# A change to a kernel

A Trainium2 kernel in Tile for eight cores. Each change is traced through the code before it is run; then its result is given, and at the end why.

## The inputs

From the reference program:

~~~python
D_MODEL = 1024
BATCH = 1
SEQ = 1024
DEPTH = 1
CONV_DIM = D_MODEL
CONV_KERNEL = 31
SSM_EXPAND = 2
SSM_DIM = SSM_EXPAND * D_MODEL
SSM_HEAD_DIM = 64
SSM_HEADS = SSM_DIM // SSM_HEAD_DIM
SSM_GROUPS = 4
SSM_STATE = 128
SSM_CONV = 4
SSM_CHUNK = 128
SSM_BC = 2 * SSM_GROUPS * SSM_STATE
FFN_DIM = 2816
FFN_CONV = 3
DN_ALPHA = (2 * DEPTH) ** 0.25
DN_BETA = (8 * DEPTH) ** -0.25
LN_EPS = 1e-5
RMS_EPS = 1e-5
IN_SIZES = (2 * CONV_DIM, SSM_DIM, SSM_DIM + SSM_BC, SSM_HEADS, D_MODEL, D_MODEL)
IN_DIM = sum(IN_SIZES)
kernel_name = "hybrid_conformer_ssd_deepnorm"
~~~

The reference program's inputs, by name, type and shape, before any split over the cores:

~~~text
x: bfloat16 [1, 1024, 1024]
ln_in_g: bfloat16 [1024]
ln_in_b: bfloat16 [1024]
w_in: bfloat16 [1, 1024, 9248]
conv_dw_w: bfloat16 [1, 31, 1024]
conv_dw_b: bfloat16 [1, 1024]
conv_ln_g: bfloat16 [1, 1024]
conv_ln_b: bfloat16 [1, 1024]
w_conv_out: bfloat16 [1, 1024, 1024]
ssm_conv_w: bfloat16 [1, 4, 3072]
ssm_conv_b: bfloat16 [1, 3072]
ssm_dt_bias: bfloat16 [1, 32]
ssm_a_log: bfloat16 [1, 32]
ssm_d: bfloat16 [1, 32]
ssm_norm_w: bfloat16 [1, 2048]
w_ssm_out: bfloat16 [1, 2048, 1024]
w_o: bfloat16 [1, 1024, 1024]
ln1_g: bfloat16 [1, 1024]
ln1_b: bfloat16 [1, 1024]
w_ffn_up: bfloat16 [1, 1024, 5632]
ffn_dw_w: bfloat16 [1, 3, 5632]
ffn_dw_b: bfloat16 [1, 5632]
w_ffn_down: bfloat16 [1, 2816, 1024]
ln2_g: bfloat16 [1, 1024]
ln2_b: bfloat16 [1, 1024]
~~~

## The kernel

This version passes the check below. Parts that the changes do not touch are left out, as marked.

~~~python
import contextlib
import concourse.bass as bass
import concourse.tile as tile
from concourse import mybir
from concourse.replica_groups import get_cc_xor_peer_info
from concourse.libnrt import PhysicalAddress, get_dma_mask_from_physical, logical_to_physical_core_id
BF = mybir.dt.bfloat16
F32 = mybir.dt.float32
ACT = mybir.ActivationFunctionType
OP = mybir.AluOpType
ALL8 = ("core_a", "core_b", "hbm")
ALPHA = 2.0 ** 0.25
EPS = 1e-5
def input_shard_spec():
    return {
        "x": (None, ALL8, None),
        "conv_dw_w": (None, None, ALL8),
        "conv_dw_b": (None, ALL8),
        "ssm_dt_bias": (None, ALL8),
        "ssm_a_log": (None, ALL8),
        "ssm_d": (None, ALL8),
    }
def kernel(tc, ins, outs):
    nc = tc.nc
    ins = {k: v[tuple([slice(None)] * len(v.shape))] for k, v in ins.items()}
    out = outs[0]
    groups = [list(range(8))]
    pid = nc.partition_id()
    es = contextlib.ExitStack()
    with es:
        cst = es.enter_context(tc.sbuf_pool(name="cst", bufs=1))
        wp = es.enter_context(tc.sbuf_pool(name="wp", bufs=1))
        big = es.enter_context(tc.sbuf_pool(name="big", bufs=1))
        wk = es.enter_context(tc.sbuf_pool(name="wk", bufs=2))
        psA = es.enter_context(tc.psum_pool(name="psA", bufs=2))
        psV = es.enter_context(tc.psum_pool(name="psV", bufs=2))
        psB = es.enter_context(tc.psum_pool(name="psB", bufs=2))
        psC = es.enter_context(tc.psum_pool(name="psC", bufs=2))
        def sync_after(ins_, tgt):
            tc.add_manual_dep(ins_.ins, tgt.ins.name,
                              mybir.DependencyInfo(mybir.DependencyClass.Sync, mybir.DependencyReason.DATA),
                              reason="order")
        def mm(*a, **k):
            return tc.keep_in_program_order(nc.tensor.matmul(*a, **k))
        keep = tc.keep_in_program_order
        def tp(*a):
            return tc.keep_in_program_order(nc.tensor.transpose(*a))
        xo = cst.tile([128, 1024], BF, name="xo")
        for q in range(2):
            (nc.sync, nc.scalar)[q].dma_start(out=xo[:, q * 512:(q + 1) * 512], in_=ins["x"][0][:, q * 512:(q + 1) * 512])
        rowL = cst.tile([16, 128], BF, name="rowL")
        for q, nm in enumerate(("ln_in_g", "ln_in_b")):
            tc.keep_in_program_order((nc.sync, nc.scalar)[q].dma_start(out=rowL[q * 8:q * 8 + 8, :], in_=ins[nm].rearrange("(k p) -> k p", p=128)))
        ones = cst.tile([128, 128], BF, name="ones")
        nc.vector.memset(ones[:], 1.0)
        ident = cst.tile([128, 128], BF, name="ident")
        pair = cst.tile([128, 128], F32, name="pair")
        nc.vector.memset(pair[:], 0.0)
        ule = cst.tile([128, 128], BF, name="ule")
        ggt = cst.tile([128, 128], BF, name="ggt")
        nc.gpsimd.affine_select(out=ident[:], in_=ones[:], pattern=[[-1, 128]], compare_op=OP.is_equal,
                                fill=0.0, base=0, channel_multiplier=1)
        nc.gpsimd.affine_select(out=ule[:], in_=ones[:], pattern=[[1, 128]], compare_op=OP.is_ge,
                                fill=0.0, base=0, channel_multiplier=-1)
        nc.gpsimd.affine_select(out=ggt[:], in_=ones[:], pattern=[[-1, 128]], compare_op=OP.is_gt,
                                fill=0.0, base=0, channel_multiplier=1)
        zer = cst.tile([128, 512], BF, name="zer")
        nc.vector.memset(zer[:], 0.0)
        mhalf = cst.tile([128, 8], F32, name="mhalf")
        nc.vector.memset(mhalf[:], -0.5)
        def rows(name, parts, width):
            return cst.tile([parts, width], BF, name=name)
        def vecs(name, src, blocks, nrow):
            v = cst.tile([128, len(blocks), nrow], F32, name=name)
            pt = psB.tile([128, len(blocks), nrow], BF, name="pt_" + name, tag="pb")
            for b, (o, m) in enumerate(blocks):
                tp(pt[:m, b, :], src[:, o:o + m], ident[:nrow, :nrow])
            if all(m == 128 for _, m in blocks):
                nc.vector.tensor_copy(v[:], pt[:])
            else:
                for b, (o, m) in enumerate(blocks):
                    nc.vector.tensor_copy(v[:m, b], pt[:m, b])
            return v
        dtb = cst.tile([128, 4], BF, name="dtb")
        alg = cst.tile([128, 4], BF, name="alg")
        tc.keep_in_program_order(nc.scalar.dma_start(out=dtb[:], in_=ins["ssm_dt_bias"][0].partition_broadcast(128)))
        tc.keep_in_program_order(nc.scalar.dma_start(out=alg[:], in_=ins["ssm_a_log"][0].partition_broadcast(128)))
        rowC = rows("rowC", 33, 128)
        nc.vector.memset(rowC[:], 0.0)
        nc.scalar.dma_start(out=rowC[0:31, :], in_=ins["conv_dw_w"][0])
        nc.scalar.dma_start(out=rowC[32:33, :], in_=ins["conv_dw_b"])
        gB = (pid // 2) * 128
        w_in = ins["w_in"][0].rearrange("(k p) c -> p k c", p=128)
        wdt = wp.tile([128, 8, 4], BF, name="wdt")
        wall = wp.tile([128, 8 * 1280], BF, name="wall", tag="slW")
        wpos = [0]
        def ldw(off, n, after=None):
            t = wall[:, wpos[0]:wpos[0] + 8 * n].rearrange("p (k c) -> p k c", k=8)
            wpos[0] += 8 * n
            d_ = nc.sync.dma_start(out=t, in_=w_in[:, :, bass.ds(off, n)])
            if after is not None:
                sync_after(d_, after)
            return t
        oBC = gB + (pid % 2) * 512
        wX = [ldw(pid * 256 + 4096, 128)]
        wBC = ldw(oBC + 6144, 128)
        rowS = rows("rowS", 5, 384)
        scw = ins["ssm_conv_w"][0]
        scb = ins["ssm_conv_b"]
        for r_, n_, v_ in ((0, 4, scw), (4, 1, scb)):
            nc.sync.dma_start(out=rowS[r_:r_ + n_, 0:256], in_=v_[:, bass.ds(pid * 256, 256)])
            nc.sync.dma_start(out=rowS[r_:r_ + n_, 256:384], in_=v_[:, bass.ds(oBC + 2048, 128)])
        nc.sync.dma_start(out=wdt[:], in_=w_in[:, :, bass.ds(pid * 4 + 7168, 4)])
        sA = big.tile([128, 24, 128], BF, name="sA", tag="xA")
        rA = big.tile([128, 24, 128], BF, name="rA", tag="xB")
        sV, sG = sA[:, 0:8], sA[:, 8:24].rearrange("p (S i) f -> p S i f", i=2)
        rV, rG = rA[:, 0:8], rA[:, 8:24].rearrange("p (S i) f -> p S i f", i=2)
        sB = big.tile([128, 8, 2, 128], BF, name="sB")
        rB = big.tile([128, 8, 2, 128], BF, name="rB")
        KORD = [(0, 4), (1, 5), (2, 6), (3, 7)]
        KPOS = {k: (pi, kk) for pi, ks in enumerate(KORD) for kk, k in enumerate(ks)}
        sT = big.tile([128, 4, 2, 128], BF, name="sT", tag="xH")
        rT = wp.tile([128, 4, 8, 2, 128], BF, name="rT", tag="slH")
        def hT(k, a, b):
            pi, kk = KPOS[k]
            return rT[:, pi, a:b, kk, :]
        def open_cc(sems, shared):
            es2 = contextlib.ExitStack()
            cc = es2.enter_context(tc.collective(replica_groups=groups, sems=sems, shared_outs=shared))
            return es2, cc
        def exchange(cc, q, dst, src, **kw):
            cc.remote_dma_broadcast_einops(dst, src, remote_sem=cc.sems[q], **kw)
            cc.wait_inc(cc.sems[q], 16, acquire=[dst])
            return cc.last_trigger
        bcT = big.tile([128, 2, 1024], BF, name="bcT", tag="slK")
        cx1, cc = open_cc(8, [rT[:], rA[:], rB[:], bcT[:]])
        mv = cst.tile([128, 3, 2], F32, name="mv")
        ve = cst.tile([128, 3], F32, name="ve")
        rstd = cst.tile([128, 3], F32, name="rstd")
        nmr = cst.tile([128, 3], F32, name="nmr")
        def ln_halves(src, i, dst, act=True):
            st = wk.tile([128, 2, 6], F32, name="bnst", bufs=4)
            for q in range(2):
                nc.vector.bn_stats(out=st[:, q], in_=src[q])
            nc.vector.bn_aggr(out=mv[:, i], in_=st[:].rearrange("p a b -> p (a b)"))
            nc.vector.tensor_scalar(ve[:, i:i + 1], mv[:, i, 1:2], EPS, None, OP.add)
            nc.gpsimd.tensor_tensor(rstd[:, i:i + 1], ve[:, i:i + 1], mhalf[:, 0:1], OP.pow)
            nc.vector.scalar_tensor_tensor(nmr[:, i:i + 1], mv[:, i, 0:1], -1.0, rstd[:, i:i + 1], OP.mult, OP.mult)
            if act:
                nc.scalar.activation(dst[:, 0:512], src[0], ACT.Identity, bias=nmr[:, i:i + 1], scale=rstd[:, i:i + 1])
            else:
                nc.vector.tensor_scalar(dst[:, 0:512], src[0], rstd[:, i:i + 1], nmr[:, i:i + 1], OP.mult, OP.add)
            nc.vector.tensor_scalar(dst[:, 512:1024], src[1], rstd[:, i:i + 1], nmr[:, i:i + 1], OP.mult, OP.add)
        def gather_T(src, dst, ring, q0, g_, b_):
            pth = [psB.tile([128, 4, 128], BF, name=f"pt_h{q}", tag="pb") for q in range(2)]
            for k in (0, 4, 1, 5, 2, 6, 3, 7):
                tp(pth[k // 4][:, k % 4], src[:, k * 128:(k + 1) * 128], ident[:])
            for pi in range(4):
                nc.scalar.activation(dst[:, pi, 0], pth[0][:, pi], ACT.Identity, bias=b_(pi), scale=g_(pi))
                nc.vector.tensor_scalar(dst[:, pi, 1], pth[1][:, pi], g_(pi + 4), b_(pi + 4), OP.mult, OP.add)
                last_ = exchange(cc, q0 + pi, ring[:, pi], dst[:, pi], repeat="R p k f -> S p R k f")
            return last_
        def busy(n):
            pw_ = psC.tile([128, 512], F32, name="pwarm", tag="pc")
            for _ in range(n):
                mm(pw_[:], ones[:], zer[:], start=True, stop=True)
        busy(8)
        xn = big.tile([128, 1024], BF, name="xn")
        vL = vecs("vL", rowL, [(0, 128)], 16)
        e32 = cst.tile([128, 32], BF, name="e32")
# ... lines 171 to 173 left out
        ln_halves([xo[:, 0:512], xo[:, 512:1024]], 0, xn, act=False)
        lastT = gather_T(xn, sT, rT, 0, lambda k: vL[:, 0, k:k + 1], lambda k: vL[:, 0, 8 + k:9 + k])
        def late(eng=None, **kw):
            sync_after((eng or nc.sync).dma_start(**kw), lastT)
        wX.append(ldw(pid * 256 + 4224, 128, lastT))
        wG = ldw(pid * 128 + 1024, 128, lastT)
        wA = ldw(pid * 128, 128, lastT)
        dsk = cst.tile([128, 4], BF, name="dsk")
        late(nc.gpsimd, out=dsk[:], in_=ins["ssm_d"][0].partition_broadcast(128))
        rowM = rows("rowM", 48, 128)
        RM = {}
        r = 0
        for nm, n in (("conv_ln_g", 8), ("conv_ln_b", 8), ("ssm_norm_w", 16), ("ln1_g", 8), ("ln1_b", 8)):
# ... lines 187 to 194 left out
        wsv = ins["w_ssm_out"][0].rearrange("(k p) c -> p k c", p=128)
        wso = [None, wp.tile([128, 8, 1024], BF, name="wso1", tag="slB")]
        wco = wp.tile([128, 8, 1024], BF, name="wco", tag="slC")
        busy(6)
        psw = psB.tile([128, 3, 2, 2], F32, name="psw", tag="pb")
        psb = psB.tile([128, 8], F32, name="psb", tag="pb")
# ... lines 201 to 209 left out
        vB = cst.tile([128, 4], F32, name="vB")
        nc.vector.tensor_copy(vB[:], psb[:, 0:4])
        e64 = cst.tile([128, 64], BF, name="e64")
        for g in range(2):
            nc.vector.tensor_copy(e64[g * 64:g * 64 + 64, :], ident[g * 64:g * 64 + 64, g * 64:g * 64 + 64])
        vSb = cst.tile([128, 12], BF, name="vSb")
        nc.vector.tensor_copy(vSb[:], psw[:].rearrange("p q j g -> p (q j g)"))
        dsw = wp.tile([128, 12, 64], BF, name="dsw")
        nc.vector.tensor_tensor(dsw[:], e64[:].unsqueeze(1).to_broadcast([128, 12, 64]),
                                vSb[:].unsqueeze(2).to_broadcast([128, 12, 64]), OP.mult)
        pcw = psB.tile([128, 4, 8], F32, name="pcw", tag="pb")
# ... lines 221 to 224 left out
        vCb = cst.tile([128, 32], BF, name="vCb")
        nc.vector.tensor_copy(vCb[:], pcw[:].rearrange("p g k -> p (g k)"))
        dcw = wp.tile([128, 32, 32], BF, name="dcw")
        nc.vector.tensor_tensor(dcw[:], e32[:].unsqueeze(1).to_broadcast([128, 32, 32]),
                                vCb[:].unsqueeze(2).to_broadcast([128, 32, 32]), OP.mult)
        def proj(w, c0, half, between=None):
            ps = psA.tile([128, 512], F32, name="ps", tag="pa")
            for k in range(8):
                mm(ps[:], w[:, k, c0:c0 + 128], hT(k, half * 4, half * 4 + 4), start=(k == 0), stop=(k == 7))
                if between is not None:
                    next(between, None)
            return ps
        def h8(ap):
            return ap.rearrange("p (a b) -> p a b", b=64)
        def hs8(half):
            return slice(half * 64, half * 64 + 64)
        rawt = big.tile([128, 3, 1028], BF, name="rawt", tag="slI")
        raw = [rawt[:, q] for q in range(3)]
        cvd = [big.tile([128, 1024], BF, name=f"cvd{q}") for q in range(4)]
# ... lines 244 to 246 left out
        RsT = wp.tile([128, 3, 2, 1026], BF, name="RsT", tag="slA")
        Rs = [RsT[:, q] for q in range(3)]
        def stack2(q):
            for g in range(2):
                for s_ in range(2):
                    d_ = (nc.sync, nc.gpsimd)[s_].dma_start(out=Rs[q][s_ * 64:s_ * 64 + 64, g, :], in_=raw[q][g * 64:g * 64 + 64, s_:s_ + 1026])
            return d_
        def stack(dst, src, n, engs):
            for g in range(4):
                for s_ in range(4):
                    engs[s_ % 2].dma_start(out=dst[s_ * 32:s_ * 32 + 32, g, 0:n], in_=src[g * 32:g * 32 + 32, s_:s_ + n])
        def evac_raw(q, half, ps, act=False):
            dst = raw[q][:, 3 + half * 512:3 + half * 512 + 512]
            if act:
                return nc.scalar.copy(dst, ps[:])
            return nc.vector.tensor_copy(dst, ps[:])
        eal = cst.tile([128, 4], F32, name="eal")
        nc.scalar.activation(eal[:], alg[:], ACT.Exp)
        psr = {}
        for q in (2, 0):
            for half in range(2):
                pool, tg = ((psV, "pv"), (psA, "pa"))[q // 2]
                psr[q, half] = pool.tile([128, 512], F32, name="psr", tag=tg)
        pdt = psB.tile([128, 8, 4], F32, name="pdt", tag="pb")
        mm(pdt[:].rearrange("p a b -> p (a b)"), ones[:], zer[:, 0:32], start=True, stop=False, skip_group_check=True)
        for pi, ks in enumerate(KORD):
            for c in range(8):
                for k in ks:
                    mm(pdt[:, c], hT(k, c, c + 1).rearrange("p a f -> p (a f)"), wdt[:, k], start=False, stop=(pi == 3 and k == ks[1]),
                       skip_group_check=True)
            for q in (2, 0):
                for half in range(2):
                    for k in ks:
                        mm(psr[q, half][:], (wBC if q == 2 else wX[0])[:, k, :], hT(k, half * 4, half * 4 + 4),
                           start=(pi == 0 and k == ks[0]), stop=(pi == 3 and k == ks[1]), skip_group_check=True)
        dtr = cst.tile([128, 8, 4], F32, name="dtr")
        dt = cst.tile([128, 8, 4], F32, name="dt")
        t1 = cst.tile([128, 8, 4], F32, name="dt_t1")
        abf = cst.tile([128, 8, 4], BF, name="abf")
        nc.vector.tensor_tensor(dtr[:], pdt[:], dtb[:].unsqueeze(1).to_broadcast([128, 8, 4]), OP.add)
        nc.vector.scalar_tensor_tensor(t1[:], dtr[:], -1.0, dtr[:], OP.mult, OP.max)
        nc.scalar.activation(t1[:], t1[:], ACT.Exp, scale=-1.0)
        nc.scalar.activation(t1[:], t1[:], ACT.Ln, bias=1.0)
        for q in (2, 0):
            for half in range(2):
                e_ = evac_raw(q, half, psr[q, half], act=(half == 1))
                if half == 0:
                    tc.keep_in_program_order(e_)
            stack2(q)
        nc.vector.scalar_tensor_tensor(dt[:], dtr[:], 0.0, t1[:], OP.max, OP.add)
        nc.vector.scalar_tensor_tensor(abf[:], dt[:], -1.0, eal[:].unsqueeze(1).to_broadcast([128, 8, 4]), OP.mult, OP.mult)
        evac_raw(1, 0, proj(wX[1], 0, 0))
        pds = psB.tile([128, 2, 32], F32, name="pds", tag="pb")
        mm(pds[:, 0], ggt[:], abf[:].rearrange("p a b -> p (a b)"), start=True, stop=True)
        mm(pds[:, 1], ones[:], abf[:].rearrange("p a b -> p (a b)"), start=True, stop=True)
        dse = cst.tile([128, 2, 32], F32, name="dse")
        nc.scalar.activation(dse[:], pds[:], ACT.Exp)
        dsx = cst.tile([128, 8, 4], F32, name="dsx")
        nc.vector.tensor_tensor(dsx[:], dt[:], dse[:, 0].rearrange("p (a b) -> p a b", b=4), OP.mult)
        EE = big.tile([128, 2, 8, 512], BF, name="EE", tag="slE")
        E, EA = EE[:, 0], EE[:, 1]
        def decays():
            for c in range(8):
                ar = wk.tile([128, 4, 128], BF, name="ar", tag="wA", bufs=4)
                nc.vector.tensor_tensor(ar[:], ule[:].unsqueeze(1).to_broadcast([128, 4, 128]),
                                        abf[:, c].unsqueeze(2).to_broadcast([128, 4, 128]), OP.mult)
                for (L, D) in ((ggt, E), (ones, EA)):
                    if c == 0 and D is EA:
                        continue
                    pe = psC.tile([128, 512], F32, name="pe", tag="pc")
                    mm(pe[:], L[:], ar[:].rearrange("p a b -> p (a b)"), start=True, stop=True)
                    nc.scalar.activation(D[:, c], pe[:], ACT.Exp)
                    yield
        def taps4(q, half):
            ps = psV.tile([128, 512], F32, name="psv", tag="pv")
            for j in range(2):
                for g in range(2):
                    mm(ps[g * 64:g * 64 + 64, :], dsw[:, q * 4 + j * 2 + g], Rs[q][:, g, half * 512 + 2 * j:half * 512 + 2 * j + 512],
                       start=(j == 0), stop=(j == 1), skip_group_check=True)
            return ps
        def conv4(q):
            for half in range(2):
                ps = taps4(q, half)
                nc.scalar.activation(cvd[q][:, half * 512:half * 512 + 512], ps[:], ACT.Silu, bias=vB[:, q:q + 1])
        bcp = big.tile([128, 1024], BF, name="bcp", tag="slN")
        def swap_bc():
            for half in range(2):
                ps = taps4(2, half)
                nc.vector.tensor_scalar(bcp[:, half * 512:half * 512 + 512], ps[:], vB[:, 2:3], None, OP.add)
            for arm in tc.SwitchCoreId([mybir.EngineType.Pool], n=256):
                pa = arm.pa
                peer = get_cc_xor_peer_info(arm.logical, 1, node_id_4=arm.node_id_4)
                slot = bcT[:, arm.logical % 2]
                me_ = get_dma_mask_from_physical(pa.phys, pa.phys)
                cc.remote_dma(slot, bcp[:], remote_sem=cc.sems[7], pid=peer.peer_pid, routing_id=peer.peer_routing_id,
                              dma_engine_mask=peer.peer_dma_mask)
                cc.remote_dma(slot, bcp[:], remote_sem=cc.sems[7], pid=pa.pnc, routing_id=pa.rid, dma_engine_mask=me_)
                cc.wait_inc(cc.sems[7], peer.peer_dma_mask.bit_count() + me_.bit_count(), acquire=[bcT[:]])
        dec = decays()
        evac_raw(1, 1, proj(wX[1], 0, 1, dec))
        stack2(1)
        swap_bc()
        pg0 = proj(wG, 0, 0, dec)
        for _ in dec:
            pass
        conv4(0)
        def zgate(j, half, between):
            pz = proj(wZ, j * 128, half, between)
            nc.scalar.activation(sB[:, :, j, hs8(half)], h8(pz[:]), ACT.Silu)
        vpad = big.tile([128, 1056], BF, name="vpad", tag="slO")
        nc.vector.memset(vpad[:, 0:30], 0.0)
        nc.vector.memset(vpad[:, 1054:1056], 0.0)
        def glu_half(half):
            pg = pg0 if half == 0 else proj(wG, 0, half)
            sg = wk.tile([128, 512], BF, name="sg", tag="wB", bufs=2)
            nc.scalar.activation(sg[:], pg[:], ACT.Tanh, scale=0.5)
            nc.vector.tensor_scalar(sg[:], sg[:], 0.5, 0.5, OP.mult, OP.add)
            yield
            pa = proj(wA, 0, half)
            nc.vector.tensor_tensor(vpad[:, 30 + half * 512:30 + half * 512 + 512], pa[:], sg[:], OP.mult)
            yield
        gl = [glu_half(0), glu_half(1)]
        next(gl[0])
        BT, CT = cvd[2], cvd[3]
        for half in range(2):
            for q in (3, 2):
                hs_ = slice(half * 512, half * 512 + 512)
                sil = tc.keep_in_program_order(nc.scalar.activation(cvd[q][:, hs_], bcT[:, q - 2, hs_], ACT.Silu))
                if half == 0 and q == 3:
                    swapped = sil
        wZ = ldw(pid * 256 + 2048, 256, swapped)
        for k, (w_, v_) in enumerate(((wso[1], wsv[:, 8:16]), (wco, ins["w_conv_out"][0].rearrange("(k p) c -> p k c", p=128)))):
            sync_after(nc.sync.dma_start(out=w_[:], in_=v_), swapped)
        next(gl[0])
        conv4(1)
        next(gl[1])
        M = E.rearrange("p c (h l) -> p c h l", l=128)
        CS = EA.rearrange("p c (h l) -> p c h l", l=128)
        for c in range(1, 8):
            nc.gpsimd.tensor_tensor(CS[:, c], CS[:, c], CT[:, c * 128:(c + 1) * 128].unsqueeze(1).to_broadcast([128, 4, 128]), OP.mult)
        Bt = big.tile([128, 8, 128], BF, name="Bt", tag="slN")
        pt = psB.tile([128, 8, 128], BF, name="pt_b", tag="pb")
# ... lines 389 to 391 left out
        cbm = big.tile([128, 8, 128], BF, name="cbm", tag="slM")
        for g in range(2):
            pc = psC.tile([128, 4, 128], F32, name="pcb", tag="pc")
            for c in range(4):
                cs = slice((g * 4 + c) * 128, (g * 4 + c + 1) * 128)
                mm(pc[:, c], BT[:, cs], CT[:, cs], start=True, stop=True)
            nc.vector.tensor_tensor(cbm[:, g * 4:g * 4 + 4], pc[:], ule[:].unsqueeze(1).to_broadcast([128, 4, 128]), OP.mult)
        next(gl[1])
        Rv = wp.tile([128, 4, 1052], BF, name="Rv", tag="slD")
        stack(Rv, vpad, 1052, (nc.sync, nc.gpsimd))
        wso[0] = wp.tile([128, 8, 1024], BF, name="wso0", tag="slA")
        nc.sync.dma_start(out=wso[0][:], in_=wsv[:, 0:8])
        def late3(**kw):
            sync_after(nc.sync.dma_start(**kw), swapped)
        wGa = ldw(pid * 128 + 7200, 128, swapped)
        wGb = ldw(pid * 128 + 8224, 128, swapped)
        hown = big.tile([128, 4, 2, 2, 64], BF, name="hown")
        for hh in range(2):
            for kk in range(2):
                late3(out=hown[:, :, kk, hh, :], in_=rT[:, :, bass.ds(pid // 2 + hh * 4, 1), kk, bass.ds((pid % 2) * 64, 64)].rearrange("p a o f -> p a (o f)"))
        bc = {}
        bcol = cst.tile([128, 4, 512], BF, name="bcol")
        for i_, nm in enumerate(("ln1_g", "ln1_b", "ln2_g", "ln2_b")):
            for n in range(2):
                late3(out=bcol[n * 64:n * 64 + 64, i_], in_=ins[nm].flatten()[n * 512:n * 512 + 512].partition_broadcast(64))
            bc[nm] = bcol[:, i_]
        for nm in ("ln1_g", "ln1_b"):
            nc.gpsimd.tensor_scalar(bc[nm], bc[nm], ALPHA, 0.0, OP.mult, OP.add)
        nc.gpsimd.tensor_scalar(hown[:], hown[:], ALPHA, 0.0, OP.mult, OP.add)
        xdt = big.tile([128, 8, 256], BF, name="xdt", tag="slJ")
        xTt = big.tile([128, 2, 16, 64], BF, name="xTt", tag="slX")
        xds = big.tile([128, 8, 256], BF, name="xds", tag="slK")
        def scale_x(eng, D_, src, w_, c4):
            eng.tensor_tensor(D_[:, c4 * 4:c4 * 4 + 4].rearrange("p c (h q) -> p (c h) q", q=64), src,
                              w_[:, c4 * 4:c4 * 4 + 4].rearrange("p c h -> p (c h)").unsqueeze(2).to_broadcast([128, 16, 64]), OP.mult)
        for c4 in range(2):
            pt = psB.tile([128, 4, 256], BF, name="pt_xx", tag="pb")
            for c in range(4):
                for j in range(2):
                    cc_ = (c4 * 4 + c) * 128
                    tp(pt[:, c, j * 128:(j + 1) * 128], cvd[j][:, cc_:cc_ + 128], ident[:])
            px = pt[:].rearrange("p c (h q) -> p (c h) q", q=64)
            scale_x(nc.vector, xds, px, dsx, c4)
            nc.scalar.copy(xTt[:, c4], px)
            scale_x(nc.gpsimd, xdt, xTt[:, c4], dt, c4)
        S = big.tile([128, 8, 256], BF, name="S", tag="slL")
        def chain():
            for c in range(7):
                ps = psC.tile([128, 256], F32, name="pst", tag="pc")
                mm(ps[:], Bt[:, c], xds[:, c], start=True, stop=True)
                if c == 0:
                    nc.vector.tensor_copy(S[:, 1], ps[:])
                else:
                    for h in range(4):
                        hs = slice(h * 64, h * 64 + 64)
                        nc.vector.scalar_tensor_tensor(S[:, c + 1, hs], S[:, c, hs], dse[:, 1, c * 4 + h:c * 4 + h + 1], ps[:, hs], OP.mult, OP.add)
                for c_ in ((0, 1) if c == 0 else (c + 1,)):
                    keep(nc.vector.tensor_tensor(M[:, c_], M[:, c_], cbm[:, c_].unsqueeze(1).to_broadcast([128, 4, 128]), OP.mult))
                if c > 0:
                    yield
                    yield
                    yield
                    yield
        ch = chain()
        for j in range(2):
            for half in range(2):
                zgate(j, half, ch)
        for _ in ch:
            pass
        ddk = wp.tile([128, 2, 128], BF, name="ddk")
        dskf = cst.tile([128, 2], F32, name="dskf")
        for hh in range(2):
            nc.vector.tensor_copy(dskf[hh * 64:hh * 64 + 64, :], dsk[hh * 64:hh * 64 + 64, :].rearrange("p (j h) -> p j h", h=2)[:, :, hh])
        for j in range(2):
            nc.vector.tensor_scalar(ddk[:, j], ident[:], dskf[:, j:j + 1], None, OP.mult)
        for c4 in range(2):
            for j in range(2):
                py = psC.tile([128, 512], F32, name="py", tag="pc")
                mm(py[:], ddk[:, j], cvd[j][:, c4 * 512:c4 * 512 + 512], start=True, stop=False, skip_group_check=True)
                for c in range(4):
                    ci = c4 * 4 + c
                    for (L_, D_) in ((xdt, M), (S, CS)):
                        if ci == 0 and L_ is S:
                            continue
                        for hh in range(2):
                            h = j * 2 + hh
                            mm(py[hh * 64:hh * 64 + 64, c * 128:(c + 1) * 128], L_[:, ci, h * 64:h * 64 + 64], D_[:, ci, h],
                               start=False, stop=(ci == 0 or L_ is S), skip_group_check=True)
                nc.vector.tensor_tensor(sB[:, :, j, hs8(c4)], h8(py[:]), sB[:, :, j, hs8(c4)], OP.mult)
        exchange(cc, 4, rB[:], sB[:], rearrange="R p S i f -> S p R i f")
        vM = vecs("vM", rowM, [(0, 128)], 48)
        vF = vecs("vF", rowF, [(0, 128), (128, 128), (256, 96), (352, 128), (480, 128), (608, 96)], 4)
        def VM(nm, k):
            return vM[:, 0, RM[nm] + k:RM[nm] + k + 1]
        pcv = [psV.tile([128, 512], F32, name="psc", tag="pv") for _ in range(2)]
        for half in range(2):
            for st_ in range(8):
                for g in range(4):
                    mm(pcv[half][g * 32:g * 32 + 32, :], dcw[:, g * 8 + st_],
                       Rv[:, g, half * 512 + 4 * st_:half * 512 + 4 * st_ + 512],
                       start=(st_ == 0), stop=(st_ == 7), skip_group_check=True)
            dst = sV[:, :, hs8(half)]
            if half == 0:
                nc.scalar.activation(dst, h8(pcv[half][:]), ACT.Identity, bias=vB[:, 3:4])
            else:
                nc.vector.tensor_scalar(dst, h8(pcv[half][:]), vB[:, 3:4], None, OP.add)
        exchange(cc, 5, rV, sV, rearrange="R p S f -> S p R f")
        def rows_of(ps_, n, scl, nm):
            vv = cst.tile([128, n], F32, name="vv_" + nm)
            rs_ = cst.tile([128, n], F32, name="rs_" + nm)
            nc.vector.tensor_scalar(vv[:], ps_[:], scl, EPS, OP.mult, OP.add)
            tc.keep_in_program_order(nc.gpsimd.tensor_tensor(rs_[:], vv[:], mhalf[:, 0:n], OP.pow))
            dg = wk.tile([128, n, 128], BF, name="dg_" + nm, bufs=1)
            for g in range(n):
                nc.vector.tensor_scalar(dg[:, g], ident[:], rs_[:, g:g + 1], None, OP.mult)
            pq = psB.tile([128, n, 128], F32, name="pq_" + nm, tag="pb")
            mm(pq[:].rearrange("p a b -> p (a b)"), ones[:], dg[:].rearrange("p a b -> p (a b)"), start=True, stop=True)
            rb = wk.tile([128, n, 128], BF, name="rb_" + nm, bufs=1)
            nc.vector.tensor_copy(rb[:], pq[:])
            return rb
        def gate(gi, w, half):
            pg = proj(w, 0, half)
            nc.scalar.activation(sG[:, :, gi, hs8(half)], h8(pg[:]), ACT.Tanh, scale=0.5)
        yqn = big.tile([128, 2, 2048], BF, name="yqn", tag="slI")
# ... lines 516 to 518 left out
        pr = psB.tile([128, 4], F32, name="prr", tag="pb")
        for g in range(4):
            nc.vector.tensor_tensor(yq[:, g], yr[:, g], yr[:, g], OP.mult)
        gate(0, wGa, 0)
        for g in range(4):
            for q in range(4):
                mm(pr[:, g:g + 1], yq[:, g, q * 128:(q + 1) * 128], ones[:, 0:1], start=(q == 0), stop=(q == 3))
        gate(0, wGa, 1)
        rr = rows_of(pr, 4, 1.0 / 512, "rr")
        def norm_y(g):
            for q in range(4):
                nc.vector.scalar_tensor_tensor(yn[:, g, q * 128:q * 128 + 128], yr[:, g, q * 128:q * 128 + 128],
                                               VM("ssm_norm_w", g * 4 + q), rr[:, g], OP.mult, OP.mult)
        norm_y(2)
        gate(1, wGb, 0)
        cvt = wp.tile([128, 4, 8, 128], BF, name="cvt", tag="slD")
        dv, dq, vs, t1m = [cvt[:, q] for q in range(4)]
        pm = psB.tile([128, 128], F32, name="pm", tag="pb")
        for R in range(8):
            mm(pm[:], ones[:], rV[:, R], start=(R == 0), stop=(R == 7))
        mu = wk.tile([128, 128], BF, name="mu")
        nc.vector.tensor_scalar(mu[:], pm[:], 1.0 / 1024, None, OP.mult)
        nc.vector.tensor_tensor(dv, rV, mu[:].unsqueeze(1).to_broadcast([128, 8, 128]), OP.subtract)
        nc.vector.tensor_tensor(dq, dv, dv, OP.mult)
        gate(1, wGb, 1)
        sentA = exchange(cc, 6, rG, sG, rearrange="R p S i f -> S p R i f")
        norm_y(3)
        pbs = [psA.tile([128, 4, 128], F32, name=f"pyb{q}", tag="pa") for q in range(2)]
        for q in range(2):
            mm(pbs[q][:].rearrange("p a b -> p (a b)"), ones[:], zer[:], start=True, stop=False, skip_group_check=True)
        def ssm_out(g):
            for m in range(8):
                for q in range(4):
                    k = g * 4 + q
                    mm(pbs[m // 4][:, m % 4], wso[k // 8][:, k % 8, m * 128:(m + 1) * 128], yn[:, g, q * 128:(q + 1) * 128],
                       start=False, stop=(k == 7), skip_group_check=True)
        ssm_out(2)
        pv = psB.tile([128, 1], F32, name="pvv", tag="pb")
        for R in range(8):
# ... lines 558 to 560 left out
        crs = rows_of(pv, 1, 1.0 / 1024, "cr")
        nc.vector.tensor_tensor(dv, dv, crs[:].to_broadcast([128, 8, 128]), OP.mult)
        norm_y(1)
        for R in range(8):
            nc.scalar.activation(vs[:, R], dv[:, R], ACT.Silu, bias=VM("conv_ln_b", R), scale=VM("conv_ln_g", R))
        ssm_out(0)
        ssm_out(1)
        nc.vector.tensor_scalar(rG, rG, 0.5, 0.5, OP.mult, OP.add)
        cx1.close()
        wo = wp.tile([128, 8, 1024], BF, name="wo", tag="slH")
        d = nc.sync.dma_start(out=wo[:], in_=ins["w_o"][0].rearrange("(k p) c -> p k c", p=128))
        sync_after(d, sentA)
        wup = wp.tile([128, 8, 2, 352], BF, name="wup", tag="slW")
        wuv = ins["w_ffn_up"][0].rearrange("(k p) c -> p k c", p=128)
        for q in range(2):
            d = nc.sync.dma_start(out=wup[:, :, q, :], in_=wuv[:, :, bass.ds(pid * 352 + q * 2816, 352)])
            sync_after(d, sentA)
        mix = big.tile([128, 8, 128], BF, name="mix", tag="slM")
        for q in range(2):
            nc.vector.tensor_tensor(t1m[:, q * 4:q * 4 + 4], pbs[q][:], rG[:, q * 4:q * 4 + 4, 1, :], OP.mult)
        for q in range(2):
            pa = psV.tile([128, 4, 128], F32, name="pya", tag="pv")
            for m in range(4):
                for R in range(8):
                    mm(pa[:, m], wco[:, R, (q * 4 + m) * 128:(q * 4 + m + 1) * 128], vs[:, R], start=(R == 0), stop=(R == 7))
            t2 = wk.tile([128, 4, 128], BF, name="t2m", tag="wB", bufs=2)
            nc.vector.tensor_tensor(t2[:], pa[:], rG[:, q * 4:q * 4 + 4, 0, :], OP.mult)
            nc.vector.tensor_tensor(mix[:, q * 4:q * 4 + 4], t2[:], t1m[:, q * 4:q * 4 + 4], OP.add)
        wdv = ins["w_ffn_down"][0].rearrange("(R q) c -> q R c", q=352)
        MJ = [128, 128, 96]
        wdn = []
        def ldwdn(j, after):
            t = wp.tile([128, 8, 1024], BF, name=f"wdn{j}", tag="sl" + "BAC"[j])
            d_ = nc.sync.dma_start(out=t[:MJ[j]], in_=wdv[j * 128:j * 128 + MJ[j]])
            if after is not None:
                sync_after(d_, after)
            wdn.append(t)
        ldwdn(0, sentA)
        for a_ in range(2):
            for b_ in range(2):
                nc.vector.tensor_scalar(pair[a_ * 64:a_ * 64 + 64, b_ * 64:b_ * 64 + 64], ident[a_ * 64:a_ * 64 + 64, a_ * 64:a_ * 64 + 64],
                                        0.5, None, OP.mult)
        sH = big.tile([128, 2, 4, 2, 64], BF, name="sH", tag="xH")
        rH = big.tile([128, 2, 2, 8, 4, 64], BF, name="rH", tag="slE")
        sFt = big.tile([128, 2, 3, 8, 64], BF, name="sFt", tag="xA")
        rFt = big.tile([128, 2, 3, 8, 64], BF, name="rFt", tag="xB")
        nc.vector.memset(sFt[96:128, 0, 2], 0.0)
        cx2, cc = open_cc(7, [rH[:], rFt[:]])
        epsc = cst.tile([128, 3], F32, name="epsc")
        nc.vector.memset(epsc[:], 0.0)
        nc.vector.memset(epsc[:, 1:2], EPS)
        def ln_stat(ps):
            st = wk.tile([128, 6], F32, name="bnst", bufs=4)
            s2 = wk.tile([128, 3], F32, name="s2", bufs=4)
            keep(nc.vector.bn_stats(out=st[:], in_=ps[:]))
            keep(nc.vector.bn_aggr(out=s2[:, 0:2], in_=st[:]))
            keep(nc.vector.scalar_tensor_tensor(s2[:, 1:2], s2[:, 0:1], s2[:, 0:1], s2[:, 1:2], OP.mult, OP.add))
            keep(nc.vector.tensor_scalar(s2[:, 2:3], s2[:, 0:1], -1.0, None, OP.mult))
            return s2
        def ln_rstd(s2):
            p2 = psV.tile([128, 3], F32, name="p2", tag="pv")
            mm(p2[:], pair[:], epsc[:], start=True, stop=False)
            mm(p2[:], pair[:], s2[:], start=False, stop=True)
            q2 = wk.tile([128, 5], F32, name="q2", bufs=4)
            keep(nc.vector.tensor_copy(q2[:, 0:3], p2[:]))
            nc.vector.scalar_tensor_tensor(q2[:, 3:4], q2[:, 0:1], q2[:, 2:3], q2[:, 1:2], OP.mult, OP.add)
            tc.keep_in_program_order(nc.gpsimd.tensor_tensor(q2[:, 4:5], q2[:, 3:4], mhalf[:, 0:1], OP.pow))
            return q2[:, 0:1], q2[:, 4:5]
        def w_out(h):
            ps = psA.tile([128, 512], F32, name="pwo", tag="pa")
            mm(ps[:], ones[:], zer[:], start=True, stop=False, skip_group_check=True)
            for pi in range(4):
                for n in range(2):
                    mm(ps[n * 64:n * 64 + 64, pi * 128:pi * 128 + 128], hown[:, pi, n, h, :], ident[:], start=False, stop=False, skip_group_check=True)
            yield ps
            for c in range(8):
                for n in range(2):
                    mm(ps[n * 64:n * 64 + 64, :], mix[:, c, hs8(h)], wo[:, c, n * 512:(n + 1) * 512], start=False, stop=(c == 7), skip_group_check=True)
                yield ps
        h1n = big.tile([128, 2, 512], BF, name="h1n", tag="slN")
        h1a = big.tile([128, 2, 512], BF, name="h1a", tag="slK")
        def spread(h):
            pts = [psB.tile([128, 2, 2, 64], BF, name=f"pt_h1{q}", tag="pb") for q in range(2)]
# ... lines 644 to 650 left out
                    nc.vector.tensor_scalar(sH[:, h, f, n], pts[1][:, pp, n], VM("ln1_g", f + 4 * n), VM("ln1_b", f + 4 * n), OP.mult, OP.add)
# ... lines 652 to 654 left out
        def residual(h):
            tc.keep_in_program_order(nc.vector.tensor_tensor(h1a[:, h], h1n[:, h], bc["ln1_g"], OP.mult))
            nc.vector.tensor_tensor(h1a[:, h], h1a[:, h], bc["ln1_b"], OP.add)
# ... lines 658 to 661 left out
        for _ in range(6):
            pw1 = next(w1)
        m0, r0 = ln_rstd(st0)
        for _ in w1:
# ... lines 666 to 679 left out
        ub = big.tile([128, 4, 516], BF, name="ub", tag="slI")
        ut = cst.tile([128, 6, 2], BF, name="ut")
        nc.vector.memset(ut[:], 0.0)
        un = [0]
        def up(h, j):
# ... lines 685 to 687 left out
            for s in range(2):
# ... lines 689 to 691 left out
                uu.append((u, pool.tile([128, 512], F32, name="pu", tag=tg)))
            def up_mm(s, pp):
                for kk in range(4):
                    k = 2 * pp + kk // 2 + 4 * (kk % 2)
                    mm(uu[s][1][:m], wup[:, k, s, j * 128:j * 128 + m], rH[:, h, pp, :, kk, :], start=(pp == 0 and kk == 0), stop=(pp == 1 and kk == 3))
            for s, pp in (((0, 0), (1, 0), (0, 1), (1, 1)) if j == 0 and h == 0 else ((0, 0), (0, 1), (1, 0), (1, 1))):
                up_mm(s, pp)
            for s in range(2):
# ... lines 700 to 705 left out
                a = wk.tile([128, 512], BF, name=f"cva{s}", tag="wA", bufs=4)
                b = wk.tile([128, 512], BF, name="cvb", tag="wC", bufs=2)
                b2 = wk.tile([128, 512], BF, name="cvc", tag="wC2", bufs=2)
# ... lines 709 to 714 left out
            ag = wk.tile([128, 512], BF, name="ag", tag="wB", bufs=2)
            keep(nc.scalar.activation(ag[:m], cv[0][:m], ACT.Silu))
            keep(nc.vector.tensor_tensor(sFt[:m, h, j], h8(ag[:m]), h8(cv[1][:m]), OP.mult))
        def sendF(q, h, j0, j1, m):
            exchange(cc, q, rFt[:m, h, j0:j1], sFt[:m, h, j0:j1], rearrange="R p j S f -> S p j R f")
# ... lines 720 to 728 left out
        o1 = big.tile([128, 2, 512], BF, name="o1", tag="slO")
        sO = big.tile([128, 2, 512], BF, name="sO", tag="xH")
        rO = wp.tile([128, 2, 8, 512], BF, name="rO", tag="slH")
        cx3, cc = open_cc(3, [rO[:]])
        ov = out[0].rearrange("(h R t) (n f) -> h n t R f", h=2, t=64, n=2)
        def down(h):
            ps = psA.tile([128, 512], F32, name="pd", tag="pa")
            mm(ps[:], ident[:], h1a[:, h], start=True, stop=False, skip_group_check=True)
            for j in range(3):
                m = MJ[j]
                for R in range(8):
                    for n in range(2):
                        mm(ps[n * 64:n * 64 + 64, :], rFt[:m, h, j, R], wdn[j][:m, R, n * 512:(n + 1) * 512],
                           start=False, stop=(j == 2 and R == 7), skip_group_check=True)
                    yield ps
        def finish_half(h, ps, st, parts):
            m_, r_ = ln_rstd(st)
            keep(nc.vector.scalar_tensor_tensor(o1[:, h], ps[:], m_, bc["ln2_g"], OP.subtract, OP.mult))
            ET = mybir.EngineType
# ... lines 748 to 750 left out
                keep(nc.vector.scalar_tensor_tensor(sO[:, h, c], o1[:, h, c], r_, bc["ln2_b"][:, c], OP.mult, OP.add))
            for arm in tc.SwitchCoreId([ET.Pool, ET.SP, ET.Activation], n=256):
# ... lines 753 to 761 left out
                else:
                    if h == 0:
                        cc.wait_entry_barrier(synchronizes=[rO[:]])
                    for n in range(2):
                        (nc.sync if n == 0 else nc.scalar).dma_start(out=ov[h, n, :, 0], in_=sO[n * 64:n * 64 + 64, h])
                    for q, c in enumerate(cols):
                        cc.wait_inc(cc.sems[h + q], sum(m.bit_count() for m in masks[1:]), acquire=[rO[:, h, 1:, c]])
                        for n in range(2):
                            (nc.sync if n == 0 else nc.scalar).dma_start(out=ov[h, n, :, 1:, c], in_=rO[n * 64:n * 64 + 64, h, 1:, c])
# ... lines 771 to 774 left out
        for _ in range(5):
# ... lines 776 to 782 left out
~~~

## The check

Each version is built for the chip and then run in the instruction-level simulator with its race detector on. The run must end, and the outputs must be finite and agree with the reference within bounds. A version can fail by a data race, a semaphore race, a deadlock, NaN or inf, wrong values, a read of memory that it has not written, or a refusal by the build. The simulator fills memory that was never written with NaN and refuses most reads of bytes that still belong to an earlier tile. Tile gives a tile its slot at its first write; tiles of one tag take their slots in the order in which the code first writes them, while other ready work may be reordered; a deadlock over slots is found when the kernel is built.

## Change 1, to the kernel above

~~~diff
--- before.py
+++ after.py
@@ -40,8 +40,10 @@
             tc.add_manual_dep(ins_.ins, tgt.ins.name,
                               mybir.DependencyInfo(mybir.DependencyClass.Sync, mybir.DependencyReason.DATA),
                               reason="order")
+        lastmm = [None]
         def mm(*a, **k):
-            return tc.keep_in_program_order(nc.tensor.matmul(*a, **k))
+            lastmm[0] = tc.keep_in_program_order(nc.tensor.matmul(*a, **k))
+            return lastmm[0]
         keep = tc.keep_in_program_order
         def tp(*a):
             return tc.keep_in_program_order(nc.tensor.transpose(*a))
@@ -104,13 +106,13 @@
         oBC = gB + (pid % 2) * 512
         wX = [ldw(pid * 256 + 4096, 128)]
         wBC = ldw(oBC + 6144, 128)
+        nc.sync.dma_start(out=wdt[:], in_=w_in[:, :, bass.ds(pid * 4 + 7168, 4)])
         rowS = rows("rowS", 5, 384)
         scw = ins["ssm_conv_w"][0]
         scb = ins["ssm_conv_b"]
         for r_, n_, v_ in ((0, 4, scw), (4, 1, scb)):
             nc.sync.dma_start(out=rowS[r_:r_ + n_, 0:256], in_=v_[:, bass.ds(pid * 256, 256)])
             nc.sync.dma_start(out=rowS[r_:r_ + n_, 256:384], in_=v_[:, bass.ds(oBC + 2048, 128)])
-        nc.sync.dma_start(out=wdt[:], in_=w_in[:, :, bass.ds(pid * 4 + 7168, 4)])
         sA = big.tile([128, 24, 128], BF, name="sA", tag="xA")
         rA = big.tile([128, 24, 128], BF, name="rA", tag="xB")
         sV, sG = sA[:, 0:8], sA[:, 8:24].rearrange("p (S i) f -> p S i f", i=2)
@@ -327,7 +329,10 @@
         def conv4(q):
             for half in range(2):
                 ps = taps4(q, half)
+                if half == 0:
+                    first = lastmm[0]
                 nc.scalar.activation(cvd[q][:, half * 512:half * 512 + 512], ps[:], ACT.Silu, bias=vB[:, q:q + 1])
+            return first
         bcp = big.tile([128, 1024], BF, name="bcp", tag="slN")
         def swap_bc():
             for half in range(2):
@@ -349,7 +354,7 @@
         pg0 = proj(wG, 0, 0, dec)
         for _ in dec:
             pass
-        conv4(0)
+        swapped = conv4(0)
         def zgate(j, half, between):
             pz = proj(wZ, j * 128, half, between)
             nc.scalar.activation(sB[:, :, j, hs8(half)], h8(pz[:]), ACT.Silu)
@@ -363,7 +368,9 @@
             nc.vector.tensor_scalar(sg[:], sg[:], 0.5, 0.5, OP.mult, OP.add)
             yield
             pa = proj(wA, 0, half)
-            nc.vector.tensor_tensor(vpad[:, 30 + half * 512:30 + half * 512 + 512], pa[:], sg[:], OP.mult)
+            if half == 1:
+                yield
+            keep(nc.vector.tensor_tensor(vpad[:, 30 + half * 512:30 + half * 512 + 512], pa[:], sg[:], OP.mult))
             yield
         gl = [glu_half(0), glu_half(1)]
         next(gl[0])
@@ -371,12 +378,11 @@
         for half in range(2):
             for q in (3, 2):
                 hs_ = slice(half * 512, half * 512 + 512)
-                sil = tc.keep_in_program_order(nc.scalar.activation(cvd[q][:, hs_], bcT[:, q - 2, hs_], ACT.Silu))
-                if half == 0 and q == 3:
-                    swapped = sil
+                tc.keep_in_program_order(nc.scalar.activation(cvd[q][:, hs_], bcT[:, q - 2, hs_], ACT.Silu))
         wZ = ldw(pid * 256 + 2048, 256, swapped)
-        for k, (w_, v_) in enumerate(((wso[1], wsv[:, 8:16]), (wco, ins["w_conv_out"][0].rearrange("(k p) c -> p k c", p=128)))):
-            sync_after(nc.sync.dma_start(out=w_[:], in_=v_), swapped)
+        wGa = ldw(pid * 128 + 7200, 128, swapped)
+        wGb = ldw(pid * 128 + 8224, 128, swapped)
+        sync_after(nc.sync.dma_start(out=wso[1][:], in_=wsv[:, 8:16]), swapped)
         next(gl[0])
         conv4(1)
         next(gl[1])
@@ -397,33 +403,16 @@
                 mm(pc[:, c], BT[:, cs], CT[:, cs], start=True, stop=True)
             nc.vector.tensor_tensor(cbm[:, g * 4:g * 4 + 4], pc[:], ule[:].unsqueeze(1).to_broadcast([128, 4, 128]), OP.mult)
         next(gl[1])
+        wso[0] = wp.tile([128, 8, 1024], BF, name="wso0", tag="slA")
+        nc.sync.dma_start(out=wso[0][:], in_=wsv[:, 0:8])
         Rv = wp.tile([128, 4, 1052], BF, name="Rv", tag="slD")
         stack(Rv, vpad, 1052, (nc.sync, nc.gpsimd))
-        wso[0] = wp.tile([128, 8, 1024], BF, name="wso0", tag="slA")
-        nc.sync.dma_start(out=wso[0][:], in_=wsv[:, 0:8])
-        def late3(**kw):
-            sync_after(nc.sync.dma_start(**kw), swapped)
-        wGa = ldw(pid * 128 + 7200, 128, swapped)
-        wGb = ldw(pid * 128 + 8224, 128, swapped)
-        hown = big.tile([128, 4, 2, 2, 64], BF, name="hown")
-        for hh in range(2):
-            for kk in range(2):
-                late3(out=hown[:, :, kk, hh, :], in_=rT[:, :, bass.ds(pid // 2 + hh * 4, 1), kk, bass.ds((pid % 2) * 64, 64)].rearrange("p a o f -> p a (o f)"))
-        bc = {}
-        bcol = cst.tile([128, 4, 512], BF, name="bcol")
-        for i_, nm in enumerate(("ln1_g", "ln1_b", "ln2_g", "ln2_b")):
-            for n in range(2):
-                late3(out=bcol[n * 64:n * 64 + 64, i_], in_=ins[nm].flatten()[n * 512:n * 512 + 512].partition_broadcast(64))
-            bc[nm] = bcol[:, i_]
-        for nm in ("ln1_g", "ln1_b"):
-            nc.gpsimd.tensor_scalar(bc[nm], bc[nm], ALPHA, 0.0, OP.mult, OP.add)
-        nc.gpsimd.tensor_scalar(hown[:], hown[:], ALPHA, 0.0, OP.mult, OP.add)
         xdt = big.tile([128, 8, 256], BF, name="xdt", tag="slJ")
         xTt = big.tile([128, 2, 16, 64], BF, name="xTt", tag="slX")
         xds = big.tile([128, 8, 256], BF, name="xds", tag="slK")
         def scale_x(eng, D_, src, w_, c4):
-            eng.tensor_tensor(D_[:, c4 * 4:c4 * 4 + 4].rearrange("p c (h q) -> p (c h) q", q=64), src,
-                              w_[:, c4 * 4:c4 * 4 + 4].rearrange("p c h -> p (c h)").unsqueeze(2).to_broadcast([128, 16, 64]), OP.mult)
+            keep(eng.tensor_tensor(D_[:, c4 * 4:c4 * 4 + 4].rearrange("p c (h q) -> p (c h) q", q=64), src,
+                              w_[:, c4 * 4:c4 * 4 + 4].rearrange("p c h -> p (c h)").unsqueeze(2).to_broadcast([128, 16, 64]), OP.mult))
         for c4 in range(2):
             pt = psB.tile([128, 4, 256], BF, name="pt_xx", tag="pb")
             for c in range(4):
@@ -432,10 +421,14 @@
                     tp(pt[:, c, j * 128:(j + 1) * 128], cvd[j][:, cc_:cc_ + 128], ident[:])
             px = pt[:].rearrange("p c (h q) -> p (c h) q", q=64)
             scale_x(nc.vector, xds, px, dsx, c4)
+            if c4 == 0:
+                next(gl[1])
             nc.scalar.copy(xTt[:, c4], px)
             scale_x(nc.gpsimd, xdt, xTt[:, c4], dt, c4)
         S = big.tile([128, 8, 256], BF, name="S", tag="slL")
         def chain():
+            for _ in range(3):
+                yield
             for c in range(7):
                 ps = psC.tile([128, 256], F32, name="pst", tag="pc")
                 mm(ps[:], Bt[:, c], xds[:, c], start=True, stop=True)
@@ -495,7 +488,22 @@
                 nc.scalar.activation(dst, h8(pcv[half][:]), ACT.Identity, bias=vB[:, 3:4])
             else:
                 nc.vector.tensor_scalar(dst, h8(pcv[half][:]), vB[:, 3:4], None, OP.add)
-        exchange(cc, 5, rV, sV, rearrange="R p S f -> S p R f")
+        sentV = exchange(cc, 5, rV, sV, rearrange="R p S f -> S p R f")
+        sync_after(nc.sync.dma_start(out=wco[:], in_=ins["w_conv_out"][0].rearrange("(k p) c -> p k c", p=128)), sentV)
+        def late3(**kw):
+            sync_after(nc.sync.dma_start(**kw), sentV)
+        hown = big.tile([128, 4, 2, 2, 64], BF, name="hown")
+        for hh in range(2):
+            for kk in range(2):
+                late3(out=hown[:, :, kk, hh, :], in_=rT[:, :, bass.ds(pid // 2 + hh * 4, 1), kk, bass.ds((pid % 2) * 64, 64)].rearrange("p a o f -> p a (o f)"))
+        bc = {}
+        bcol = cst.tile([128, 4, 512], BF, name="bcol")
+        for i_, nm in enumerate(("ln1_g", "ln1_b", "ln2_g", "ln2_b")):
+            for n in range(2):
+                late3(out=bcol[n * 64:n * 64 + 64, i_], in_=ins[nm].flatten()[n * 512:n * 512 + 512].partition_broadcast(64))
+            bc[nm] = bcol[:, i_]
+        for nm in ("ln1_g", "ln1_b"):
+            nc.gpsimd.tensor_scalar(bc[nm], bc[nm], ALPHA, 0.0, OP.mult, OP.add)
         def rows_of(ps_, n, scl, nm):
             vv = cst.tile([128, n], F32, name="vv_" + nm)
             rs_ = cst.tile([128, n], F32, name="rs_" + nm)
@@ -542,6 +550,7 @@
         nc.vector.tensor_tensor(dq, dv, dv, OP.mult)
         gate(1, wGb, 1)
         sentA = exchange(cc, 6, rG, sG, rearrange="R p S i f -> S p R i f")
+        nc.gpsimd.tensor_scalar(hown[:], hown[:], ALPHA, 0.0, OP.mult, OP.add)
         norm_y(3)
         pbs = [psA.tile([128, 4, 128], F32, name=f"pyb{q}", tag="pa") for q in range(2)]
         for q in range(2):
~~~

### Trace

1. The diff, hunk by hunk.
   - `mm` also records its instruction in `lastmm[0]`.
   - The `wdt` load moves above the `rowS` loads on the sync queue.
   - `conv4` returns the last matmul of its first half. `swapped` becomes that matmul for q=0 instead of the first Silu of `bcT`.
   - `glu_half` gains a `yield` for half 1 between `pa = proj(wA, 0, half)` and the `vpad` write, and the write is kept in program order. Tags `pa`, `slO`.
   - `wGa` and `wGb` are loaded earlier. `wco` moves behind the rV exchange.
   - The `wso[0]` load now precedes `stack(Rv, vpad, ...)`.
   - The `hown` and `bcol` loads and the scaling of bc move behind `sentV`. The hown scaling moves behind `sentA`.
   - `scale_x` is kept in order, a third `next(gl[1])` enters the c4 loop, and `chain` gets three leading yields.

2. `lastmm`. `taps4` issues four `mm` calls (j=0,1 by g=0,1) and then returns, so `first` is the matmul j=1, g=1 of half 0. `keep_in_program_order` returns an instruction: the old code passed its result `sil` to `sync_after`, which uses `tgt.ins.name`. `first` is assigned at half 0 and returned after half 1, so it is bound.

3. `wdt`. Its tile is allocated above the moved line, and the `pdt` matmuls read it far below. `w_in` is defined above. Only the queue position changes.

4. `swapped`. `swapped = conv4(0)` precedes `wZ = ldw(..., swapped)`, so the name exists. The awaited matmul needs `Rs[0]`, written by `stack2(0)`, and `dsw`. Neither depends on `wZ`, `wGa`, `wGb` or `wso[1]`, so no cycle arises from this dependency.

5. Is `wall` still large enough? The printed `ldw` calls are wX 128, wBC 128, wX 128, wG 128, wA 128, wZ 256, wGa 128, wGb 128, which is 1152 of 1280 columns. The calls are only reordered, so `wpos` ends at the same value and no slices overlap. `wGa` and `wGb` are bound before `gate` uses them.

6. `glu_half`. The generator for half 1 is run by hand with the new yields.
   - First `next(gl[1])`, after `conv4(1)`: `pg = proj(wG, 0, 1)`, the Tanh, the affine on `sg`, then the first yield.
   - Second `next(gl[1])`, after the cbm loop: `pa = proj(wA, 0, 1)`, then `if half == 1: yield`. No write to `vpad` has been issued.
   - Third `next(gl[1])`, in the c4 loop at c4 == 0: the tensor_tensor into `vpad[:, 542:1054]`, then the last yield.
   Half 0 keeps its two steps: `next(gl[0])` gives sg, and the second gives `vpad[:, 30:542]`.

7. Question: does everything that reads `vpad` come after the third `next`? The text between the second and third is: the `wso[0]` tile and its DMA, the `Rv` tile, `stack(Rv, vpad, 1052, (nc.sync, nc.gpsimd))`, then xdt, xTt, xds, `scale_x`, and the c4 loop. The stack call comes before the third `next`.
   Its DMAs read `src[g * 32:g * 32 + 32, s_:s_ + n]` with n = 1052. For s_=0 that is columns 0 to 1051; for s_=3 it is 3 to 1054. All sixteen DMAs read columns 542 to 1051.

8. Who has written those columns by then? The memsets write 0:30 and 1054:1056, and half 0 writes 30:542. Nothing printed writes 542:1054 before the stack. Could the three omitted lines 389 to 391 advance the generator? The diff does not alter them, and in the old code the two printed `next(gl[1])` calls already used both yields, so a further plain `next` there would have ended the generator and raised at the last one. They therefore hold no such step.

9. Could Tile place the write before the stack DMAs? Dependencies come from the access history in the order in which the code issues instructions. A DMA traced before the write is a reader of the earlier contents, and the later tensor_tensor is ordered behind it as a write after a read. The `keep` orders the write behind the c4=0 `scale_x` on VectorE and does not move it forward. Thus the DMAs read 542:1054 before the write on every schedule.

10. What lies in those bytes? `vpad` is the first tile of tag `slO`, and `o1` comes much later, with `bufs=1`. No earlier tile of that tag wrote the slot, so the bytes were never written and hold the simulator's NaN fill. The DMA reads 512 unwritten columns on every partition. If the copy itself were allowed, `Rv` would carry NaN into the `dcw` matmuls. The first event is the read itself.

11. Does a deadlock come before it? The held `pa` bank: tag `pa` has two slots. Between the second and third `next` the code uses only psB, and `chain` and `zgate` start after the loop, so no new `pa` tile is needed. The write waits for the sixteen stack DMAs. These wait for the `slD` slot, first used by `Rv`; the `wso[0]` load waits for the `slA` readers in `conv4` and `swap_bc`, all issued earlier. No cycle.

12. `chain`. Three yields are added to the six groups of four, giving 27. Four `zgate` calls pull up to 32, and `for _ in ch` drains the rest. The S and M updates still precede the `py` matmuls.

13. `wco`, `hown`, `bcol`. `sentV` is the trigger of exchange 5. `wco` is read in the `pya` matmuls, after its write. The `hown` loads read `rT` before `wo` takes tag `slH`, and `hown` is scaled after its loads and read in `w_out`. `bc` is scaled before `residual`. The operands of the moved GpSimd instructions are all in SBUF, which that engine can access.

14. Weighing: the moved loads, new wait targets and extra yields in `chain` close. The delayed half-1 `vpad` write does not: `stack` stayed ahead of it, so unwritten columns are read on every schedule. That points to a refusal for a read of memory never written; the next likeliest report is NaN further on.

Verdict before the run: it reads memory that it has not written, or goes out of bounds (chance of passing: 3 in 100).

### Result

The version read memory that it had not written, or went out of bounds.

~~~text
concourse.bass_interp.WorkerFailure: Worker process crashed during simulation: 1 (exit code 1), 2 (exit code 1), 3 (exit code 1), 4 (exit code 1), 5 (exit code 1), 6 (exit code 1), 7 (exit code 1), 8 (exit code 1)
Worker 1 raised RuntimeError: Attempt to read data for sbuf tensor vpad_1342 (id: 70) accessed memory that's partially uninitialized
(The other workers' errors are in this exception's `raised`, and on stderr.)
~~~

## Trying a fix

Steps 7 to 9 found it: the unwritten part of `vpad_1342` is `vpad[:, 542:1054]`, read by `stack(Rv, vpad, 1052, ...)` before the third `next(gl[1])` writes it. The stack has to follow that call; keeping the call late preserves the intended delay.

~~~diff
--- before.py
+++ after.py
@@ -406,6 +406,4 @@
         wso[0] = wp.tile([128, 8, 1024], BF, name="wso0", tag="slA")
         nc.sync.dma_start(out=wso[0][:], in_=wsv[:, 0:8])
-        Rv = wp.tile([128, 4, 1052], BF, name="Rv", tag="slD")
-        stack(Rv, vpad, 1052, (nc.sync, nc.gpsimd))
         xdt = big.tile([128, 8, 256], BF, name="xdt", tag="slJ")
         xTt = big.tile([128, 2, 16, 64], BF, name="xTt", tag="slX")
@@ -424,4 +422,6 @@
             if c4 == 0:
                 next(gl[1])
+                Rv = wp.tile([128, 4, 1052], BF, name="Rv", tag="slD")
+                stack(Rv, vpad, 1052, (nc.sync, nc.gpsimd))
             nc.scalar.copy(xTt[:, c4], px)
             scale_x(nc.gpsimd, xdt, xTt[:, c4], dt, c4)
~~~

All sixteen DMAs now follow both `vpad` halves and the memsets, so columns 0 to 1054 are written. `Rv` is still bound before the `dcw` matmuls and before `cvt` takes `slD`. The `vpad` write waits for the first VectorE `scale_x`, which needs none of the stack DMAs, so no cycle appears. The remaining risk is a fault among the moved `wco`, `hown` and `bcol` loads that the first read hid; their printed dependencies close. Chance of passing: 88 in 100.

The patched version passed the check.

The pass confirms the cause and shows that nothing fatal hid behind the read; the patched version was not run on a chip. The patch cures the fault: the copies now depend on both halves' writes, with no wait added by hand. It gives up only the place of `stack` ahead of the first `scale_x`. After the c4 loop would also do. The moved loads were tested together, not one by one.

## Why change 1 failed

The deciding rule is Tile's dependency tracking, applied to the order of the code: a read issued before a write takes the earlier contents, and the later write waits behind it. In the kernel before change 1, the second `next(gl[1])` did the write itself, ahead of `stack`.

The output on a chip would be wrong too (not run): stale bytes would reach `Rv`, and nothing printed copies `vpad` again, so the second half of the convolution would be wrong.

The trace in hindsight. The forecast was right. Steps 6 and 7 decided it, and the message names `vpad`, as step 10 predicted. Recounted: 1152 of 1280 columns in step 5, 27 yields against 32 pulls in step 12, and sixteen copies in step 7 all hold. One detail is inexact, and it does not bear on the verdict. Step 10 gives 512 unwritten columns for each copy, but that holds only for `s_` 2 and 3: the copies for `s_` 0 take 510 and those for `s_` 1 take 511. Step 8 argued about the left-out lines 389 to 391; the result settles that they do not write all of those columns. The version was built and ran as far as this read, so no deadlock over slots came before it, as step 11 concluded. That run stopped there, so by itself it does not show steps 12 and 13; the patched version, which keeps the remaining hunks of change 1, passed the check.

To carry over. When a yield is added to a generator that issues instructions, recount its `next` calls and check that every reader that needs the values it writes, here `stack` on `vpad`, is issued after the `next` that now performs the write.
